# A change to a kernel

A Trainium2 kernel in raw Bass. Each change is traced through the code before it is run; then its result is given, and at the end why.

## The inputs

From the reference program:

~~~python
D_MODEL = 2048
BATCH = 1
SEQ = 256
DEPTH = 1
N_MIXERS = 2
N_META = 16
CONV_WIDTH = 31
HEAD_DIM = 64
N_HEADS = D_MODEL // HEAD_DIM
N_KV_HEADS = N_HEADS // 8
GROUP = N_HEADS // N_KV_HEADS
WINDOW = 128
BLOCK = 128
N_BUCKETS = 32
MAX_DISTANCE = 128
D_FF = ((8 * D_MODEL + 3 * 256 - 1) // (3 * 256)) * 256
QKV_WIDTH = (N_HEADS + 2 * N_KV_HEADS) * HEAD_DIM
RMS_EPS = 1e-6
LN_EPS = 1e-5
NEG_INF = -1e30
CHUNK = 64
CONV_WIDTH_2 = 1024
CONV_K = 3
SGU_WIDTH = 1024
SGU_HEADS = 8
SGU_HEAD_DIM = SGU_WIDTH // SGU_HEADS
SGU_BLOCK = 128
N_BRANCH = 2
IN_COLS = 3 * CONV_WIDTH_2 + 2 * SGU_WIDTH + N_BRANCH * D_MODEL
N_GROUPS = 4
EXPERTS_PER_GROUP = 4
N_EXPERTS = N_GROUPS * EXPERTS_PER_GROUP
TOP_K_INNER = 2
D_EXPERT = D_MODEL // 4
EPS = 1e-6
_drawn_inputs = setup_inputs
def setup_inputs(seed=0):
    out = dict(first_inputs(seed))
    for name, value in second_inputs(seed + 1).items():
        if name != "x":
            out[name + "_2"] = value
    return out
def setup_inputs(seed=0):
    import zlib
    import numpy as np
    out = dict(_drawn_inputs(seed))
    spreads = {}
    factors = {'norm_ffn_post': 3.191,
     'norm_mix_g_2': 3.529,
     'sgu_ln_g_2': 8.0,
     'sgu_ln_b_2': 29.941,
     'sgu_b_s_2': 6.987,
     'norm_ffn_g_2': 4.716,
     'b_router_group_2': 4.571,
     'b_router_expert_2': 64.0,
     'norm_final_g_2': 7.892}
    for name, (base, spread) in spreads.items():
        noise = np.random.default_rng([zlib.crc32(name.encode()), seed]).standard_normal(out[name].shape)
        drawn = base * np.exp(spread * noise) if base else spread * noise
        out[name] = jnp.asarray(drawn.astype(out[name].dtype))
    for name, factor in factors.items():
        out[name] = (out[name] * factor).astype(out[name].dtype)
    return out
~~~

## The kernel

This version passes the check below. Parts that the changes do not touch are left out, as marked.

~~~python
from contextlib import ExitStack, contextmanager
import concourse.bass as bass
from concourse import mybir
ALU = mybir.AluOpType
ACT = mybir.ActivationFunctionType
AX_X = mybir.AxisListType.X
F32 = mybir.dt.float32
F32R = mybir.dt.float32r
BF16 = mybir.dt.bfloat16
I32 = mybir.dt.int32
P = 128
PANEL = 2048
RING = 4
SLOTS = 6
BANK = 512
ds = bass.ds
class Tally:
    def __init__(self, sem):
        self.sem, self.base, self.k = sem, 0, 0
    def mark(self, instruction):
        instruction.then_inc(self.sem, 1)
        self.k += 1
    def wait(self, eng, back=0):
        eng.wait_ge(self.sem, self.base + (self.k - back))
@contextmanager
def rounds(eng, count, *counted):
    before = [t.k for t, _ in counted]
# ... lines 28 to 42 left out
):
    D = x.shape[2]
    T = x.shape[1]
# ... lines 46 to 48 left out
    TOK = T // P
    NC = D // BANK
# ... lines 51 to 55 left out
    CW = conv_w_2.shape[2]
    CT = CW // P
    SW = sgu_ln_g_2.shape[1]
# ... lines 59 to 65 left out
    ET = DE // P
# ... lines 67 to 69 left out
    assert T == 2 * P and D == PANEL and SW == HEADS * P and SBLK == P and PAD >= 0 and CW == SW
    A = 0
    B = A + 2 * KT
    C = B + KT
    DN = C + 2 * FT
    ZV = DN + FT
    CH = ZV + 8
    BG = CH + 2 * CT
    U = BG + CT
    GT = U + CT
    UP = GT + 2 * KT
    G = UP + 2 * CT
    MOE = G + KT
# ... lines 83 to 89 stand in the diff
    F_END = F_UP + 4 * CT
    ctx = ExitStack()
    with ctx:
        arena_at = -(-nc.sbuf_base // 32) * 32
        def sb(name, shape, dt=F32):
            return ctx.enter_context(nc.sbuf_tensor(name, shape, dt))
        def sem(name):
            return ctx.enter_context(nc.semaphore(name))
        BIG = FT * T
        big = sb("big", [P, BIG])
        MR = 2 * KT * P + 2 * D + 2 * P + 2 * P + 2 * 2 * ET * P
        moe_r = nc.alloc_sbuf_tensor_at("moe_r", [P, MR], F32R, offset=arena_at)
        moe_f = nc.alloc_sbuf_tensor_at("moe_f", [P, BIG - MR], F32, offset=arena_at + 4 * MR)
        raw = sb("raw", [P, RING, PANEL])
        whi = sb("whi", [P, 2, PANEL], F32R)
        wlo = sb("wlo", [P, 2, PANEL], F32R)
        xT = sb("xT", [P, KT * 2 * TM], F32R)
        h = sb("h", [P, TOK, D])
        tmp = sb("tmp", [P, TOK, D])
        gB = sb("gB", [P, D])
# ... lines 110 to 112 left out
        ones = sb("ones", [P, P])
# ... lines 114 to 120 left out
        zrow = sb("zrow", [1, BANK], BF16)
        ps = ctx.enter_context(nc.psum_tensor("ps", [P, 8, BANK], F32))
# ... lines 123 to 130 left out
        cv = big[:, conv_at:conv_at + KT * T].rearrange("p (k c) -> p k c", k=KT)
# ... lines 132 to 143 left out
        xs = wk[:, 2 * T:5 * T].rearrange("p (s c) -> p s c", s=3)
        sg = wk[:, 5 * T:7 * T].rearrange("p (s c) -> p s c", s=2)
        sgA = wk[:, 0:2 * TM].rearrange("p (s c) -> p s c", s=2)
        meanb, rstdb = wk[:, 0:T], wk[:, T:2 * T]
# ... lines 148 to 153 left out
        osq = [tmp[:, 1, 2 * DE:2 * DE + BANK], tmp[:, 1, 2 * DE + BANK:2 * DE + 2 * BANK], wk[:, BANK:2 * BANK], wk[:, 2 * BANK:3 * BANK]]
        INFO, INFOS = 96, 100
        S_at = 2 * KT * P + 2 * D
        Sel = moe_r[:, S_at:S_at + 2 * P].rearrange("p (t c) -> p t c", t=TOK)
        hT_at = S_at + 4 * P
        hT, hT_last = (moe_r[:, hT_at + b * 2 * ET * P:hT_at + (b + 1) * 2 * ET * P].rearrange("p (o k c) -> p o k c", o=2, k=ET)
                       for b in range(2))
        iota = moe_f[:, 0:P]
        tok_rows = tmp[:, 0, :]
        gsl = tmp[:, 1, 0:DE]
        hid = tmp[:, 1, DE:2 * DE]
        V_PRE, V_BIN, V_BDW, V_LG, V_LB, V_FPRE, V_MIX2 = 0, 16, 48, 64, 80, 96, 112
        V_DW = P
        V_CW2 = 5 * P
        V_FG2 = V_CW2 + 3 * CT
# ... lines 169 to 175 stand in the diff
        negK = big[:, sq_at + 2 * T:sq_at + 3 * T]
        assert sq_at + 3 * T <= BIG
# ... lines 178 to 183 stand in the diff
        RS2, BIAS2 = 52, 54
        rsB = (tmp[:, 0, 0:T], big[:, pext_at + 2 * (T + 2):pext_at + 2 * (T + 2) + T])
        rs_d = tmp[:, 1, 0:T].rearrange("p (t c) -> p t c", t=TOK)
        assert pext_at + 2 * (T + 2) + T <= BIG
        usq_scr = big[:, 0:8 * BANK].rearrange("p (b c) -> p b c", b=8)
        x_d = tmp[:, 0, 0:T].rearrange("p (t c) -> p t c", t=TOK)
        meta_d = tmp[0:META, 0, T:T + META]
        FIRST_ROWS, FIRST_TURN = (4, 5, 6, 7), (3, 1, 2, 4)
        OHG = TOK * (GROUPS + EXPERTS) + 2 + 2 * 4 * TOK
        GATE = OHG + 4 * 4 * TOK
        assert MOE % RING == 0 and (3 * ET) % SLOTS == 0 and JOB % SLOTS == 0
        def expert_raw(s):
            return raw[:, s % SLOTS, :] if s % SLOTS < RING else more_raw[:, s % SLOTS - RING, :]
        def expert_whi(s):
            return whi[:, s % 3, :] if s % 3 < 2 else third[:, 0, :]
# ... lines 199 to 203 left out
        hi_ready = sem("hi_ready")
        lo_pool = sem("lo_pool")
        lo_ready = sem("lo_ready")
        mm_done = sem("mm_done")
# ... lines 208 to 214 left out
        gain_in = sem("gain_in")
# ... lines 216 to 220 left out
        ws_ready = sem("ws_ready")
# ... lines 222 to 233 left out
        pe_taps = sem("pe_taps")
        prod_ready = sem("prod_ready")
        pool_conv = sem("pool_conv")
        shift_sum = sem("shift_sum")
        shift_ready = sem("shift_ready")
        recentred = sem("recentred")
        biasK_ready = sem("biasK_ready")
        biasK_read = sem("biasK_read")
        sq_ready = sem("sq_ready")
        prod_added = sem("prod_added")
        acc_clear = sem("acc_clear")
        sq_added = sem("sq_added")
        last_prod = sem("last_prod")
        last_pool = sem("last_pool")
# ... lines 248 to 253 stand in the diff
        open_done = sem("open_done")
        act_hi = sem("act_hi")
        act_lo = sem("act_lo")
        tok_done = sem("tok_done")
        post_done = sem("post_done")
        feat_half = sem("feat_half")
        feat_free = sem("feat_free")
        sig_c = sem("sig_c")
        hid_ready = sem("hid_ready")
        vsq = sem("vsq")
        varg = sem("varg")
# ... lines 265 to 336 left out
        dve_own = sem("dve_own")
# ... lines 338 to 343 left out
        def _(sp):
            def panel(n, s, src, rows, first=False):
                slot = s % RING
                if not first:
                    if isinstance(n, int) and n + s - RING < B:
                        sp.wait_ge(lo_pool, n + s - RING + 1)
                    else:
                        sp.wait_ge(lo_ready, n + (s - RING - B + 1))
                dst = raw[:, slot, :].rearrange("p (k c) -> p k c", c=rows)
                sp.dma_start(dst, src).then_inc(raw_in[slot], 16)
# ... lines 354 to 374 left out
            with sp.Fori(1, B // 4) as r:
                n = r * 4
                for s in range(4):
# ... lines 378 to 381 left out
                    sp.dma_start(dst, columns(w_in, n * (P // 2) + (g * D + m * P))).then_inc(raw_in[slot], 16)
# ... lines 383 to 400 left out
            with sp.Fori(0, (8) // 4) as r:
                j = r * 4
                for s in range(4):
                    src = w_in_2[0, ds((j + s) * (2 * P), 2 * P), 3 * CW + SW:3 * CW + 2 * SW]
# ... lines 405 to 425 left out
            def expert_panel(n, s, src, width, first=False):
                if first and s < RING:
                    sp.wait_ge(lo_ready, n + (s - RING - B + 1))
                elif first and s < SLOTS:
                    sp.wait_ge(mm_done, G)
                else:
                    sp.wait_ge(lo_ready, n + (s - SLOTS - B + 1))
                sp.dma_start(expert_raw(s).rearrange("p (k c) -> p k c", c=width), src).then_inc(raw_in[s % SLOTS], 16)
            def expert_in(w, n, s0, e, first=False):
                for q in range(4):
                    src = w[ds(e * D + q * (ET * P), ET * P), :].rearrange("(a p k) f -> p a (k f)", a=1, p=P)
# ... lines 437 to 460 left out
        def _(pool):
            own = Tally(pool_own)
            own.mark(pool.memset(ident[:, :], 0.0))
            pool.memset(ones[:, :], 1.0).then_inc(ones_ready, 1)
            pool.memset(zrow[:, :], 0.0).then_inc(ones_ready, 1)
            own.wait(pool)
# ... lines 467 to 472 left out
            def panel_lo(g, s):
                pool.wait_ge(hi_ready, g * 4 + (s + 1))
                pool.tensor_tensor(wlo[:, s % 2, :], raw[:, s, :], whi[:, s % 2, :], ALU.subtract).then_inc(lo_pool, 1)
# ... lines 476 to 481 left out
            def join_prods(g, back):
                pool.wait_ge(prod_ready, g * 4 + (4 - 4 * back))
                pool.tensor_tensor(prods[0], prods[0], prods[1], ALU.add).then_inc(prod_added, 1)
            def add_prod(g, back):
                pool.wait_ge(conv_done, g * 2 + (2 - 2 * back))
                pool.wait_ge(prod_added, g + (1 - back))
                x = pair_of(g, back)
                pool.tensor_tensor(x, x, pair3(prods[0]), ALU.add).then_inc(pool_conv, 1)
            def recentre(p):
# ... lines 491 to 493 left out
                pool.tensor_tensor(x, x, negK.rearrange("p (a c) -> p a c", a=1).to_broadcast([P, 2, T]), ALU.add).then_inc(recentred, 1)
            def add_sq(g, back):
# ... lines 496 to 500 left out
                pool.tensor_tensor(sq_acc, sq_acc, sq_buf, ALU.add).then_inc(sq_added, 1)
# ... lines 502 to 509 left out
            pool.dma_start(gB[:, :], conv_b_out.to_broadcast([P, D])).then_inc(gain_in, 16)
# ... lines 511 to 525 left out
            with pool.Fori(4, PAIRS) as g:
                panel_lo(g, 0)
                join_prods(g, 2)
                panel_lo(g, 1)
                add_prod(g, 2)
                panel_lo(g, 2)
                add_sq(g, 3)
                panel_lo(g, 3)
            def join_last(i):
                pool.wait_ge(last_prod, 2 * i + 2)
                if i > 1:
                    pool.wait_ge(last_pool, i - 1)
                pool.tensor_tensor(last_prods[0], last_prods[0], last_prods[i], ALU.add).then_inc(last_pool, 1)
            join_prods(PAIRS, 2)
            add_sq(PAIRS, 3)
# ... lines 541 to 547 stand in the diff
            pool.wait_ge(open_done, 1)
            pool.dma_start(gB[:, :], norm_mix_post.to_broadcast([P, D])).then_inc(gain_in, 16)
            def lo(n, s, added):
                pool.wait_ge(add_done, added)
                pool.wait_ge(hi_ready, n + s + 1)
                pool.tensor_tensor(wlo[:, s, :], raw[:, s, :], whi[:, s, :], ALU.subtract).then_inc(lo_pool, 1)
            lo(C, 0, 8)
            lo(C, 1, 8)
            pool.wait_ge(post_done, 8)
            pool.dma_start(gB[:, :], norm_ffn_post.to_broadcast([P, D])).then_inc(gain_in, 16)
            lo(ZV, 0, 16)
            lo(ZV, 1, 16)
            pool.wait_ge(post_done, 16)
            pool.dma_start(gB[:, 0:SW], sgu_ln_g_2.to_broadcast([P, SW])).then_inc(gain_in, 16)
            pool.dma_start(gB[:, SW:2 * SW], sgu_ln_b_2.to_broadcast([P, SW])).then_inc(gain_in, 16)
            pool.wait_ge(v_ready, 2)
            pool.dma_start(gB[:, :], norm_ffn_g_2.to_broadcast([P, D])).then_inc(gain_in, 16)
# ... lines 565 to 571 left out
            own.wait(pool)
            pool.affine_select(out=wsT[:, 0, :], in_=wsT[:, 0, :], compare_op=ALU.is_gt, fill=0.0, base=0,
                               pattern=[[1, P]], channel_multiplier=-1).then_inc(tri_ready, 1)
            pool.wait_ge(mm_done, G)
            pool.iota(iota.bitcast(I32), pattern=[[1, P]], base=1, channel_multiplier=0).then_inc(tri_ready, 1)
            pool.iota(sti[:, 3:3 + TOK], pattern=[[-P, TOK]], base=2 * T, channel_multiplier=-1).then_inc(tri_ready, 1)
            for s in range(2):
                pool.wait_ge(add_done, 16 + NC * (s + 1))
                pool.dma_start(h_rows[s * P:(s + 1) * P, :], h[:, s, :]).then_inc(rows_saved, 16)
                pool.wait_ge(hi_ready, MOE + s + 1)
                pool.tensor_tensor(wlo[:, s, :], raw[:, s, :], whi[:, s, :], ALU.subtract).then_inc(lo_pool, 1)
            pool.wait_ge(gath_done, NC)
            pool.dma_start(gF, norm_final_g_2.rearrange("(a d) -> a d", a=1).to_broadcast([P, D])).then_inc(final_in, 16)
# ... lines 585 to 605 left out
        def _(a):
            own = Tally(act_own)
            fn = nc.scalar.activation
            def hi(n, s):
                if not (isinstance(n, int) and n + s < 2):
                    a.wait_ge(mm_done, n + (s - 1))
                a.wait_ge(raw_in[s % RING], n * 4 + (16 * (s // RING) + 16))
                fn(whi[:, s % 2, :], raw[:, s % RING, :], ACT.Copy).then_inc(hi_ready, 1)
            def expert_hi(n, s, r):
                if isinstance(n, int) and n == MOE and s == 2:
                    a.wait_ge(gath_done, NC)
                else:
                    a.wait_ge(whi_used, n + (s - 2 - MOE))
                    a.wait_ge(lo_ready, n + (s - 2 - B))
                a.wait_ge(raw_in[s % SLOTS], expert_landed(s, r))
                fn(expert_whi(s), expert_raw(s), ACT.Copy).then_inc(hi_ready, 1)
            def root(src, dst, scale, eps):
                fn(dst, src, ACT.Sqrt, bias=eps, scale=scale).then_inc(root_ready, 1)
# ... lines 624 to 628 left out
            a.dma_start(gB[0:META, :], meta_tokens).then_inc(meta_in, 16)
# ... lines 630 to 642 left out
            for k in range(KT):
# ... lines 644 to 648 left out
                fn(xTA[:, k, 0:TM], ps[:, k % 4, 0:TM], ACT.Copy,
                   scale=vcol[:, V_PRE + k:V_PRE + k + 1]).then_inc(xhi_ready, 1)
# ... lines 651 to 673 left out
            def pair_bias(g):
                if isinstance(g, int) and g == 2:
                    a.wait_ge(shift_sum, 1)
                    fn(negK, ps[:, 0, 0:T], ACT.Copy, scale=-1.0 / (2 * P)).then_inc(shift_ready, 1)
                    a.wait_ge(shift_ready, 1)
                else:
                    a.wait_ge(biasK_read, g - 2)
                for m in range(2):
                    fn(biasK[:, m, :], negK, ACT.Identity, bias=vcol[:, ds(g * 2 + (V_BDW + m), 1)]).then_inc(biasK_ready, 1)
            def a_group(g, tasks=()):
                for s in range(4):
# ... lines 685 to 688 left out
                    if s % 2:
                        fn(sgA[:, m, :], ps[:, 4 + s, 0:TM], ACT.Sigmoid,
                           bias=vcol[:, ds(g * 2 + (V_BIN + KT + m), 1)]).then_inc(sig_a, 1)
# ... lines 692 to 695 left out
            def diagonals(first, count):
                for i in range(first, first + count):
                    m, q = divmod(i, PE_LAST)
                    fn(diag[:, i, :], ident[:, :], ACT.Copy,
                       scale=tap_col(PAIRS, 1, m, TAPS - PE_LAST + q)).then_inc(diag_ready, 1)
# ... lines 701 to 722 left out
            pair_sq(PAIRS, 3)
            for i in range(POOL_LAST):
                if i == 3:
                    a.wait_ge(pool_conv, PAIRS - 1)
                if i == 1:
                    a.wait_ge(ws_turned, 1)
                    for b in range(2):
                        fn(wsT[:, 4 * b:4 * b + 4, :].rearrange("p h i -> p (h i)"), ps[:, 4 + b, :], ACT.Copy).then_inc(ws_ready, 1)
                for m in range(2):
                    a.wait_ge(glu_done, PAIRS * 2 + m + 1)
                    fn(last_prods[i][:, m * T:(m + 1) * T], pair_u(PAIRS, 1, m, DVE_LAST + i), ACT.Copy,
# ... lines 734 to 739 stand in the diff
                a.wait_ge(conv_done, 2 * PAIRS - 1 + m)
                fn(sq_buf[:, m * T:(m + 1) * T], cv[:, 2 * PAIRS - 2 + m, :], ACT.Square).then_inc(sq_ready, 1)
            a.wait_ge(ln_var, 1)
            root(rstdb, rstdb, 1.0, st[:, LN_EPS_AT:LN_EPS_AT + 1])
            fn(st[:, WARM + 4:WARM + 5], st[:, EPS_AT:EPS_AT + 1], ACT.Sigmoid)
            def silu_tile(j, s):
                a.wait_ge(z_ready, j + (s + 1))
                a.wait_ge(u_ready, j + (s - 1 + 2))
                fn(sg[:, s % 2, :], xs[:, s % 2, :], ACT.Sigmoid).then_inc(zs_ready, 1)
            def split_act(src, step, s, panel, ready=None):
                if ready is not None:
                    a.wait_ge(ready[0], ready[1])
                if panel is not None:
                    a.wait_ge(mm_done, panel - 1)
                fn(act[:, s % 2, 0, :], src, ACT.Copy).then_inc(act_hi, 1)
            def tile_of(v, j, s):
# ... lines 756 to 764 stand in the diff
                for s in range(4):
                    if not (last and s >= 2):
                        hi(j + B, s + 2)
                    if not (last and s >= 2):
                        split_act(xs[:, s % 2, :], S_B, s, None, (u_ready, j + (s + 3 + 2)))
                    if not last:
                        silu_tile(j, s + 4)
            with a.Fori(0, (KT - 4) // 4) as r:
                j = r * 4
                b_group(j)
            b_group(KT - 4, last=True)
            def post(q, n):
                warm(q)
                for b in range(TOK * NC):
                    if b < TOK * NC - 1:
                        a.wait_ge(tok_done, 7 * q + b + 1)
                    else:
                        a.wait_ge(mm_done, n)
# ... lines 783 to 789 left out
            def row_squares(q, t):
                a.wait_ge(add_done, 8 * q + NC * (t + 1))
                fn(tmp[:, t, :], h[:, t, :], ACT.Square, accum_out=st[:, SS + t:SS + t + 1]).then_inc(ssq_ready, 1)
# ... lines 793 to 796 left out
            def pre(ssq_at, added):
                for t in range(TOK):
                    a.wait_ge(add_done, added - 4 * (TOK - 1 - t))
                    fn(tmp[:, t, :], h[:, t, :], ACT.Square, accum_out=st[:, SS + t:SS + t + 1]).then_inc(ssq_ready, 1)
                    a.wait_ge(ssq_ready, ssq_at + t + 1)
                    root(st[:, SS + t:SS + t + 1], st[:, RT + t:RT + t + 1], 1.0 / D, st[:, EPS_AT:EPS_AT + 1])
            def turn(count, gain, bank, n, panels):
                for k in range(KT):
# ... lines 805 to 808 left out
                    fn(xT5[:, k, 0:T], ps[:, b, k % 2 * T:k % 2 * T + T], ACT.Copy,
                       scale=vcol[:, gain + k:gain + k + 1]).then_inc(xhi_ready, 1)
# ... lines 811 to 816 left out
            def half(f, s, bank):
                a.wait_ge(feat_free, f + (s + 4 - 1))
                fn(t1[:, s % 2, :], ps[:, bank, T:2 * T], ACT.Copy).then_inc(feat_half, 1)
            def c_group(g, first=False):
                for s in range(4):
                    a.wait_ge(mm_done, g * 4 + (C + s + 1))
# ... lines 823 to 825 left out
                    if s % 2:
                        a.wait_ge(feat_free, g * 4 + (F_C + s + 4))
                        a.wait_ge(hid_ready, g * 2 + (s // 2 + 2 - 1))
                        fn(sg[:, s // 2, :], xs[:, s // 2, :], ACT.Sigmoid).then_inc(sig_c, 1)
# ... lines 830 to 835 left out
            def rows(n0, src, step, count, ready):
# ... lines 837 to 841 left out
                a.wait_ge(ready[0], ready[1])
# ... lines 843 to 858 left out
            def v_sigmoids(bs):
                for b in bs:
                    a.wait_ge(varg, b + 1)
                    fn(vscr[:, b * BANK:(b + 1) * BANK], vscr[:, b * BANK:(b + 1) * BANK], ACT.Sigmoid).then_inc(vsig, 1)
            def halves(n0, f0, j, first=False):
                for s in range(4):
                    a.wait_ge(mm_done, j + (n0 + s + 1))
# ... lines 866 to 877 left out
            with a.Fori(0, (CT) // 4) as r:
                j = r * 4
                for s in range(4):
                    f = F_E + U - CH
                    a.wait_ge(mm_done, j + (U + s + 1))
# ... lines 883 to 885 left out
                    fn(sg[:, s % 2, :], xs[:, s % 2, :], ACT.Square).then_inc(usq, 1)
                    a.wait_ge(uarg, j + (s + 1))
                    fn(sg[:, s % 2, :], sg[:, s % 2, :], ACT.Sigmoid).then_inc(usig, 1)
            a.sem_inc(gate_ready, 2)
            def gt_group(j, m, last=False):
                for s in range(4):
                    f = F_E + GT - CH
                    a.wait_ge(mm_done, j + (GT + s + 1))
# ... lines 894 to 897 left out
                    fn(tile_of(tiles, j, s), xs[:, s % 2, :], ACT.Sigmoid).then_inc(gate_ready, 1)
# ... lines 899 to 1046 left out
            def job(jb, more=True):
                n = jb * JOB + MOE
                rj = jb * (JOB // SLOTS)
                for s in range(2):
                    a.wait_ge(mm_done, n + (s - 2))
                    a.wait_ge(raw_in[s], expert_landed(s, rj))
                    fn(whi[:, s, :], expert_raw(s), ACT.Copy).then_inc(hi_ready, 1)
# ... lines 1054 to 1069 left out
            for c in range(2):
                a.wait_ge(z_gained, c + 1)
                fn(orow[:, c * BANK:(c + 1) * BANK], tok_rows[:, c * BANK:(c + 1) * BANK], ACT.Copy, scale=st[:, RS:RS + 1]).then_inc(o_done, 1)
        @block.vector
        def _(v):
            own = Tally(dve_own)
            V = nc.vector
            def lo(n, s):
                v.wait_ge(hi_ready, n + (s + 1))
                V.tensor_tensor(wlo[:, s % 2, :], raw[:, s % RING, :], whi[:, s % 2, :], ALU.subtract).then_inc(lo_ready, 1)
            def expert_lo(n, s):
                v.wait_ge(mm_done, n + (s - 2))
                v.wait_ge(hi_ready, n + (s + 1))
                V.tensor_tensor(expert_wlo(s), expert_raw(s), expert_whi(s), ALU.subtract).then_inc(lo_ready, 1)
# ... lines 1084 to 1094 left out
            V.tensor_tensor(tmp[0:META, 1, :], gB[0:META, :], gB[0:META, :], ALU.mult).then_inc(meta_sq, 1)
            v.wait_ge(meta_sq, 1)
            V.reduce_sum(st[0:META, SS + 2:SS + 3], tmp[0:META, 1, :], AX_X).then_inc(meta_sq, 1)
# ... lines 1098 to 1100 left out
            V.reciprocal(st[:, RS:RS + 3], st[:, RT:RT + 3]).then_inc(scale_ready, 1)
# ... lines 1102 to 1105 left out
            for k in range(KT):
                v.wait_ge(xhi_ready, k + 1)
                V.scalar_tensor_tensor(out=xTA[:, k, TM:2 * TM], in0=ps[:, k % 4, 0:TM],
                                       scalar=vcol[:, V_PRE + k:V_PRE + k + 1], in1=xTA[:, k, 0:TM],
                                       op0=ALU.mult, op1=ALU.subtract).then_inc(xlo_ready, 1)
# ... lines 1111 to 1115 left out
            def glu(g, m):
                v.wait_ge(sig_a, g * 2 + (m + 1))
                V.scalar_tensor_tensor(out=uext[:, ds(g * 2 + m, 1), PAD:EXT].rearrange("p a c -> p (a c)"),
                                       in0=ps[:, 4 + 2 * m, 0:TM], scalar=vcol[:, ds(g * 2 + (V_BIN + m), 1)],
                                       in1=sgA[:, m, :], op0=ALU.add, op1=ALU.mult).then_inc(glu_done, 1)
            def conv_pair(g, b, taps, shifted=True, last=False):
                dsts = [cv[:, ds(g * 2 + (2 * b + m), 1), :].rearrange("p a c -> p (a c)") for m in range(2)]
                accs = [ps[:, 1, m * T:(m + 1) * T] for m in range(2)]
                for tap in range(taps):
                    if tap == TAPS // 2 and not last:
                        glu(g + (b + 1), 0)
                    for m in range(2):
                        src = uext[:, ds(g * 2 + (2 * b + m), 1), tap:tap + T].rearrange("p a c -> p (a c)")
                        w = vcol[:, ds(g * 2 + (2 * b + V_DW + tap * KT + m), 1)]
                        if tap == 0:
                            if not (isinstance(g, int) and g + b == 0):
                                v.wait_ge(conv_done, g * 2 + (2 * b + m - 1))
                            v.wait_ge(glu_done, g * 2 + (2 * b + m + 1 + 2))
                            if shifted:
                                v.wait_ge(biasK_ready, g * 2 + (2 * b - 4 + 2))
                                ins = V.scalar_tensor_tensor(out=accs[m], in0=src, scalar=w, in1=biasK[:, m, :], op0=ALU.mult, op1=ALU.add)
                            else:
                                ins = V.tensor_scalar(accs[m], src, w, vcol[:, ds(g * 2 + (2 * b + V_BDW + m), 1)], ALU.mult, ALU.add)
                        else:
                            final = tap == taps - 1 and not last
                            own.wait(v, 0 if final and m else 1)
                            if final:
                                V.scalar_tensor_tensor(out=dsts[m], in0=src, scalar=w, in1=accs[m], op0=ALU.mult, op1=ALU.add).then_inc(conv_done, 1)
                                continue
                            ins = V.scalar_tensor_tensor(out=accs[m], in0=src, scalar=w, in1=accs[m], op0=ALU.mult, op1=ALU.add)
                        own.mark(ins)
                    if tap == 2 and shifted:
                        v.sem_inc(biasK_read, 1)
                if not last:
# ... lines 1150 to 1162 stand in the diff
            conv_pair(0, 1, TAPS - 2, shifted=False)
# ... lines 1164 to 1174 stand in the diff
                t = xs[:, s % 2, :]
                if not (isinstance(j, int) and j + s < 2):
                    v.wait_ge(act_lo, j + (s - 1))
                own.mark(V.tensor_tensor(t, tile_of(cv, j, s), meanb, ALU.subtract))
            def norm_tile(j, s, centred=False):
                t = xs[:, s % 2, :]
                if not centred:
                    norm_mean(j, s)
                own.wait(v)
                own.mark(V.tensor_tensor(t, t, rstdb, ALU.mult))
                own.wait(v)
                gcol = vcol[:, ds(j + (V_LG + s), 1)]
                bcol = vcol[:, ds(j + (V_LB + s), 1)]
                V.tensor_scalar(t, t, gcol, bcol, ALU.mult, ALU.add).then_inc(z_ready, 1)
# ... lines 1189 to 1197 stand in the diff
                V.tensor_tensor(t, t, sg[:, s % 2, :], ALU.mult).then_inc(u_ready, 1)
# ... lines 1199 to 1209 stand in the diff
                norm_tile(0, s)
                silu_tile(0, s)
            def b_group(j, last=False):
                for s in range(4):
                    if not (last and s >= 2):
                        split_act(xs[:, s % 2, :], s, j + (S_B + s + 3))
                    if not last:
                        norm_tile(j, s + 4)
                    if not (last and s >= 2):
                        lo(j + B, s + 2)
                    if not last:
                        silu_tile(j, s + 4)
            v.wait_ge(ws_ready, 2)
            V.memset(wsT[HALF:P, :, 0:HALF], 0.0).then_inc(ws_ready, 1)
# ... lines 1224 to 1226 left out
            def post(q, gain):
                def gained(b):
                    v.wait_ge(ssq_ready, 2 + 10 * q + b + 1)
                    t, c = divmod(b, NC)
                    V.tensor_tensor(tmp[:, t, c * BANK:(c + 1) * BANK], ps[:, b, :],
                                    gB[:, c * BANK:(c + 1) * BANK], ALU.mult).then_inc(post_done, 1)
                def added(t):
                    v.wait_ge(root_ready, 2 + 4 * q + t + 1)
                    own.mark(V.reciprocal(st[:, RS + t:RS + t + 1], st[:, RT + t:RT + t + 1]))
                    own.wait(v)
                    v.wait_ge(post_done, 8 * q + NC * (t + 1))
                    for c in range(NC):
                        hc = h[:, t, c * BANK:(c + 1) * BANK]
                        V.scalar_tensor_tensor(out=hc, in0=tmp[:, t, c * BANK:(c + 1) * BANK], scalar=st[:, RS + t:RS + t + 1],
                                               in1=hc, op0=ALU.mult, op1=ALU.add).then_inc(add_done, 1)
                v.wait_ge(gain_in, gain)
# ... lines 1243 to 1252 left out
            def row_scales(q):
                for t in range(TOK):
                    v.wait_ge(root_ready, 2 + 4 * q + 2 + t + 1)
                    V.reciprocal(st[:, RS2 + t:RS2 + t + 1], st[:, RT + t:RT + t + 1]).then_inc(rs_ready, 1)
# ... lines 1257 to 1262 left out
            def pool_lo(count):
                v.wait_ge(lo_pool, count)
                v.sem_inc(lo_ready, 1)
# ... lines 1266 to 1268 left out
            def pre(ssq_at, root_at, gain=None):
                for t in range(TOK):
# ... lines 1271 to 1273 left out
                    own.wait(v)
                    if gain is None:
                        V.tensor_scalar(tmp[:, t, :], h[:, t, :], st[:, RS + t:RS + t + 1], None, ALU.mult).then_inc(xn_ready, 1)
                    else:
                        v.wait_ge(gain_in, gain)
                        V.scalar_tensor_tensor(out=tmp[:, t, :], in0=h[:, t, :], scalar=st[:, RS + t:RS + t + 1],
                                               in1=gB[:, :], op0=ALU.mult, op1=ALU.mult).then_inc(xn_ready, 1)
            def turn(count, gain, bank):
                for k in range(KT):
                    v.wait_ge(xhi_ready, KT * count + k + 1 + (k + 1) % 2)
                    b = bank + k // 2 % 4
                    V.scalar_tensor_tensor(out=xT5[:, k, T:2 * T], in0=ps[:, b, k % 2 * T:k % 2 * T + T],
                                           scalar=vcol[:, gain + k:gain + k + 1], in1=xT5[:, k, 0:T],
                                           op0=ALU.mult, op1=ALU.subtract).then_inc(xlo_ready, 1)
# ... lines 1288 to 1298 left out
            own.wait(v)
            def joined(f, s, bank, dst, scaled=None):
                v.wait_ge(feat_half, f + (s + 1))
                ins = V.tensor_tensor(dst, ps[:, bank, 0:T], t1[:, s % 2, :], ALU.add)
                if scaled is not None:
                    own.mark(ins)
                    own.wait(v)
                    ins = V.tensor_tensor(dst, dst, rsB[scaled], ALU.mult)
                ins.then_inc(feat_free, 1)
            def c_group(g, first=False):
                for s in range(4):
# ... lines 1310 to 1314 left out
                    if s % 2:
                        v.wait_ge(sig_c, g * 2 + (s // 2 + 1))
                        own.mark(V.tensor_tensor(sg[:, s // 2, :], sg[:, s // 2, :], xs[:, s // 2, :], ALU.mult))
                        own.wait(v)
                        v.wait_ge(feat_free, g * 4 + (F_C + s + 5))
                        V.tensor_tensor(tile_of(tiles, g * 2, s // 2), sg[:, s // 2, :], xs[:, 2, :], ALU.mult).then_inc(hid_ready, 1)
# ... lines 1321 to 1779 left out
            def job(jb, more=True):
# ... lines 1781 to 1783 left out
                v.wait_ge(mm_done, n)
# ... lines 1785 to 1798 left out
            for c in range(NC):
                if c < NC - 1:
                    v.wait_ge(y_full, jobs * (NC - 1) + c + 1)
                else:
                    v.wait_ge(mm_done, jobs * JOB + MOE)
# ... lines 1804 to 1814 left out
        def _(pe):
# ... lines 1816 to 1832 left out
            def lo_products(slot):
# ... lines 1834 to 1837 left out
                i.then_inc(mm_done, 1)
            LAG = 4
            pe.wait_ge(vec_ready, 1)
            for k in range(KT):
# ... lines 1842 to 1850 left out
                if k == LAG:
                    pe.wait_ge(hi_ready, 1)
                if k >= LAG:
                    hi_products(k - LAG, 0)
            pe.wait_ge(hi_ready, 2)
# ... lines 1856 to 1874 left out
            OPEN_W = 16
            def open_bank(bank, width=OPEN_W):
                return mm(ps[:, bank, 0:width], zrow[:, 0:P], zrow[:, 0:width], start=True, stop=True)
            def a_group(g, first=False, between=None):
                for s in range(2 if first else 0, 4):
# ... lines 1880 to 1882 left out
                    pe.wait_ge(hi_ready, g * 4 + (s + 1))
# ... lines 1884 to 1889 left out
                    i.then_inc(mm_done, 1)
# ... lines 1891 to 1900 left out
            with pe.Fori(3, PAIRS) as g:
                a_group(g)
            pe.wait_ge(ws_in, 16)
            pe.wait_ge(glu_done, 2 * PAIRS + 1)
            for hd in range(HEADS):
                t = tr(ps[:, 4 + hd // 4, (hd % 4) * P:(hd % 4 + 1) * P], wst[:, hd, :], ident[:, :])
            t.then_inc(ws_turned, 1)
            def last_taps(m):
                pe.wait_ge(glu_done, 2 * PAIRS + m + 1)
                for q in range(PE_LAST):
                    tap = TAPS - PE_LAST + q
                    pe.wait_ge(diag_ready, m * PE_LAST + q + 1)
                    i = mm(ps[:, 2, m * T:(m + 1) * T], diag[:, m * PE_LAST + q, :], uext[:, 2 * PAIRS - 2 + m, tap:tap + T],
                           start=(q == 0), stop=(q == PE_LAST - 1))
                i.then_inc(pe_taps, 1)
            def bias_bank(bank):
                c = bank % NC
                return mm(ps[:, bank, :], ident[:, :], gB[:, c * BANK:(c + 1) * BANK], start=True, stop=True)
            def column_sum(half, src):
                return mm(ps[:, 7, half * T:(half + 1) * T], ones[:, :], src, start=False, stop=True, skip_group_check=True)
# ... lines 1921 to 1926 stand in the diff
                for m in range(2):
                    column_sum(0, cv[:, 2 * p + m, :])
# ... lines 1929 to 1951 stand in the diff
                def all_banks(part, w):
                    for t in range(TOK):
                        for c in range(NC):
                            i = mm(ps[:, t * NC + c, :], act[:, s % 2, part, t * P:(t + 1) * P],
                                   w[:, s % 2, c * BANK:(c + 1) * BANK], start=False, stop=True, skip_group_check=True)
                    return i
                all_banks(0, whi)
                pe.wait_ge(act_lo, step)
                all_banks(1, whi)
                pe.wait_ge(lo_ready, n + (s + 1 - B))
                all_banks(0, wlo).then_inc(mm_done, 1)
            def last_row_pair(n, step, between=None):
                def part(s, o, w, t, chunks):
                    for c in chunks:
                        i = mm(ps[:, t * NC + c, :], act[:, s % 2, o, t * P:(t + 1) * P],
                               w[:, s % 2, c * BANK:(c + 1) * BANK], start=False, stop=True, skip_group_check=True)
                    return i
                for s in (2, 3):
                    pe.wait_ge(hi_ready, n + (s + 1))
                    pe.wait_ge(act_hi, step + s + 1)
                    part(s, 0, whi, 0, range(NC))
                    pe.wait_ge(act_lo, step + s + 1)
                    part(s, 1, whi, 0, range(NC))
                    pe.wait_ge(lo_ready, n + (s + 1 - B))
# ... lines 1976 to 1979 left out
                for c in range(NC):
                    for s in (2, 3):
# ... lines 1982 to 1984 left out
                        if s == 2 and c == NC - 1:
                            i.then_inc(mm_done, 1)
                    i.then_inc(mm_done if c == NC - 1 else tok_done, 1)
                    if between:
                        between(c)
            def first_row_panel(n, step, free):
                pe.wait_ge(hi_ready, n + 1)
                pe.wait_ge(act_hi, step)
                pe.wait_ge(act_lo, step)
                for t in range(TOK):
                    if t:
                        pe.wait_ge(feat_free, free)
                        for b in range(NC, 2 * NC):
                            open_bank(b)
                    for o, w in ((0, whi), (1, whi), (0, wlo)):
                        if w is wlo and t == 0:
                            pe.wait_ge(lo_ready, n + 1 - B)
                        for c in range(NC):
                            i = mm(ps[:, t * NC + c, :], act[:, 0, o, t * P:(t + 1) * P],
                                   w[:, 0, c * BANK:(c + 1) * BANK], start=False, stop=True, skip_group_check=True)
                i.then_inc(mm_done, 1)
# ... lines 2006 to 2014 stand in the diff
                for s in range(2):
                    row_panel(n0 + count - 4, s, step + count - 4 + s + 1)
                last_row_pair(n0 + count - 4, step + count - 4, between)
            row_stage(B, S_B, KT)
            def turn_rows_of(q, i, bank, halves=range(TOK)):
                for t in halves:
                    pe.wait_ge(add_done, 8 * q + NC * t + (NC if t == 0 else i // 2 + 1))
                    for k in range(2):
                        at = (2 * i + k) * P
                        ins = tr(ps[:, bank + i % 4, k * T + t * P:k * T + (t + 1) * P], h[:, t, at:at + P], ident[:, :])
                if 1 in halves:
                    ins.then_inc(turned, 2)
            def keep_clock(count, n):
                pe.wait_ge(post_done, 8 * count - 4)
                for _ in range(n):
# ... lines 2030 to 2039 left out
            def feature_panel(n, s, f, bank, k0=0, count=KT, part=0, width=P, arrival=None, both=both_halves, high=high_half):
                pe.wait_ge(feat_free, f)
                if part == 0:
                    pe.wait_ge(hi_ready, n + (s + 1))
# ... lines 2044 to 2050 left out
                if part == 0:
                    pe.wait_ge(lo_ready, n + (s + 1 - B))
# ... lines 2053 to 2057 left out
            def feature_stage(n0, f0, count, first=0):
                for s in range(first, first and 4):
                    feature_panel(n0, s, f0 + s + 1, 4 + s).then_inc(mm_done, 1)
                    if s == first:
                        scale_rows(1, 0)
                with pe.Fori(1 if first else 0, (count) // 4) as r:
                    j = r * 4
                    for s in range(4):
                        feature_panel(j + n0, s, j + (f0 + s + 1), 4 + s).then_inc(mm_done, 1)
# ... lines 2067 to 2076 left out
            pe.wait_ge(hi_ready, C + 1)
# ... lines 2078 to 2082 left out
            pe.wait_ge(hi_ready, C + 2)
# ... lines 2084 to 2087 left out
            for s in range(2):
# ... lines 2089 to 2094 left out
                i.then_inc(mm_done, 1)
# ... lines 2096 to 2105 left out
            for q in range(8):
# ... lines 2107 to 2120 left out
                pe.wait_ge(hi_ready, ZV + q + 1)
# ... lines 2122 to 2129 left out
                else:
                    pe.wait_ge(lo_ready, ZV + q + 1 - B)
                banks(0, wlo).then_inc(mm_done, 1)
# ... lines 2133 to 2138 left out
            pe.wait_ge(ws_ready, 3)
# ... lines 2140 to 2400 left out
~~~

## The check

Each version is built for the chip and then run in the instruction-level simulator with its race detector on. The run must end, and the outputs must be finite and agree with the reference within bounds. A version can fail by a data race, a semaphore race, a deadlock, NaN or inf, wrong values, a read of memory that it has not written, or a refusal by the build. The simulator fills memory that was never written with NaN and refuses most reads of bytes that still belong to an earlier tile. The race detector takes semaphore waits and drains, with what follows from them, as order. Queue order serves between TensorE's matmuls and transposes, except in the row-tile case below; on another engine it does not order a compute instruction's write after an earlier compute instruction's read, whatever the distance. It also counts as data races, when nothing orders them, two engines on one PSUM bank and 32-partition quadrant, reads included; two matmuls from different row tiles of one tiling mode into one bank and quadrant; and two Pool instructions in which different Q7 cores both read or both write the same 16 partitions, the cores being counted from each operand's start partition. A wait on an engine's compute instruction covers its earlier compute instructions. Most reads of SBUF or PSUM bytes last written under another tensor's name are refused, padding included.

## Change 1, to the kernel above

~~~diff
--- before.py
+++ after.py
@@ -83,7 +83,7 @@
     JOB = 3 * PER * ET
     S_B, S_D, S_G = 0, KT, KT + FT
     PAIRS = KT // 2
-    POOL_LAST, PE_LAST = 5, 9
+    POOL_LAST, PE_LAST = 6, 9
     DVE_LAST = TAPS - POOL_LAST - PE_LAST
     F_C, F_E = 0, 2 * FT
     F_UP = F_E + (UP - CH)
@@ -169,7 +169,7 @@
         vcol = vT[:, :, :].rearrange("p r c -> p (r c)")
         diag = tmp[:, :, :].rearrange("p t (k c) -> p (t k) c", c=P)
         sq_acc = tmp[:, 1, 3 * BANK:4 * BANK]
-        assert 2 * PE_LAST * P <= D + 2 * BANK
+        assert 2 * PE_LAST * P <= D + BANK
         biasK = ps[:, 0, 0:2 * T].rearrange("p (m c) -> p m c", m=2)
         sq_at = stage_at + 6 * P + HEADS * P
         sq_buf = big[:, sq_at:sq_at + 2 * T]
@@ -178,6 +178,7 @@
         wst_flat = big[:, stage_at + 6 * P:stage_at + 6 * P + HEADS * P]
         prods = [wk[:, 2 * TM:2 * TM + 2 * T], wk[:, 2 * TM + 2 * T:2 * TM + 4 * T]]
         last_prods = [big[:, stage_at:stage_at + 2 * T], wst_flat[:, 0:2 * T], wst_flat[:, 2 * T:4 * T]] + prods
+        last_prods += [tmp[:, 1, BANK:2 * BANK], tmp[:, 1, 2 * BANK:3 * BANK]]
         assert 2 * TM + 4 * T <= 7 * T
         SSQ, SS, RT, RS, MV, BN, SLOTW = 0, 8, 12, 16, 20, 24, 48
         EPS_AT, LN_EPS_AT, WARM = 88, 89, 90
@@ -248,6 +249,14 @@
         ln_var = sem("ln_var")
         conv_done = sem("conv_done")
         sums_done = sem("sums_done")
+        mean_sum = sem("mean_sum")
+        banks_open = sem("banks_open")
+        bias_set = sem("bias_set")
+        z_half = sem("z_half")
+        sig_half = sem("sig_half")
+        u_half = sem("u_half")
+        hi_half = sem("hi_half")
+        lo_half = sem("lo_half")
         z_ready = sem("z_ready")
         zs_ready = sem("zs_ready")
         u_ready = sem("u_ready")
@@ -541,7 +550,7 @@
             add_prod(PAIRS, 2)
             join_last(1)
             add_sq(PAIRS, 2)
-            for i in range(2, POOL_LAST):
+            for i in range(2, POOL_LAST + 1):
                 join_last(i)
             pool.wait_ge(hi_ready, B + 1)
             pool.tensor_tensor(wlo[:, 0, :], raw[:, 0, :], whi[:, 0, :], ALU.subtract).then_inc(lo_ready, 1)
@@ -734,6 +743,13 @@
                        scale=tap_col(PAIRS, 1, m, DVE_LAST + i)).then_inc(last_prod, 1)
                 if i == 2:
                     pair_sq(PAIRS, 2)
+            a.wait_ge(pe_taps, 2)
+            fn(last_prods[POOL_LAST], ps[:, 2, 0:2 * T], ACT.Copy).then_inc(last_prod, 2)
+            a.wait_ge(gain_in, 16)
+            a.wait_ge(banks_open, 1)
+            for bank in (3, 6, 4, 5, 0):
+                c = bank % NC
+                fn(ps[:, bank, :], gB[:, c * BANK:(c + 1) * BANK], ACT.Copy).then_inc(bias_set, 1)
             warm(3)
             a.wait_ge(sq_added, PAIRS - 1)
             for m in range(2):
@@ -756,9 +772,17 @@
                 if isinstance(j, int):
                     return v[:, j + s, :]
                 return v[:, ds(j + s, 1), :].rearrange("p a c -> p (a c)")
-            for s in range(2):
-                silu_tile(0, s)
-                split_act(xs[:, s, :], S_B, s, B + s, (u_ready, s + 1 + 2))
+            a.wait_ge(z_half, 1)
+            fn(sg[:, 0, 0:P], xs[:, 0, 0:P], ACT.Sigmoid).then_inc(sig_half, 1)
+            a.wait_ge(u_half, 1)
+            a.wait_ge(mm_done, B - 1)
+            fn(act[:, 0, 0, 0:P], xs[:, 0, 0:P], ACT.Copy).then_inc(hi_half, 1)
+            a.wait_ge(z_ready, 1)
+            fn(sg[:, 0, P:T], xs[:, 0, P:T], ACT.Sigmoid).then_inc(zs_ready, 1)
+            silu_tile(0, 1)
+            a.wait_ge(u_ready, 1 + 2)
+            fn(act[:, 0, 0, P:T], xs[:, 0, P:T], ACT.Copy).then_inc(act_hi, 1)
+            split_act(xs[:, 1, :], S_B, 1, B + 1, (u_ready, 2 + 2))
             for s in (2, 3):
                 silu_tile(0, s)
             def b_group(j, last=False):
@@ -1150,13 +1174,9 @@
                     glu(g + (b + 1), 1)
                 else:
                     own.wait(v)
-                    v.wait_ge(last_pool, POOL_LAST - 1)
+                    v.wait_ge(last_pool, POOL_LAST)
                     for m in range(2):
-                        own.mark(V.tensor_tensor(dsts[m], accs[m], last_prods[0][:, m * T:(m + 1) * T], ALU.add))
-                    for m in range(2):
-                        own.wait(v, 1 - m)
-                        v.wait_ge(pe_taps, 2)
-                        V.tensor_tensor(dsts[m], dsts[m], ps[:, 2, m * T:(m + 1) * T], ALU.add).then_inc(conv_done, 1)
+                        V.tensor_tensor(dsts[m], accs[m], last_prods[0][:, m * T:(m + 1) * T], ALU.add).then_inc(conv_done, 1)
             glu(0, 0)
             glu(0, 1)
             conv_pair(0, 0, TAPS - 2, shifted=False)
@@ -1164,11 +1184,12 @@
             with rounds(v, PAIRS - 3, (own, 2 * (TAPS - 3))) as g:
                 conv_pair(g, 2, TAPS - 2)
             conv_pair(0, PAIRS - 1, DVE_LAST, last=True)
-            v.wait_ge(sums_done, 1)
+            v.wait_ge(mean_sum, 1)
             own.mark(V.tensor_scalar(meanb, ps[:, 7, 0:T], 1.0 / D, None, ALU.mult))
             own.wait(v)
             own.mark(V.tensor_tensor(xs[:, 2, :], meanb, meanb, ALU.mult))
             own.wait(v)
+            v.wait_ge(sums_done, 1)
             V.scalar_tensor_tensor(out=rstdb, in0=ps[:, 7, T:2 * T], scalar=1.0 / D, in1=xs[:, 2, :],
                                    op0=ALU.mult, op1=ALU.subtract).then_inc(ln_var, 1)
             def norm_mean(j, s):
@@ -1189,9 +1210,24 @@
             norm_mean(0, 0)
             norm_mean(0, 1)
             v.wait_ge(root_ready, 2)
-            own.mark(V.reciprocal(rstdb, rstdb))
-            own.wait(v)
             v.sem_inc(u_ready, 2)
+            xs_half = [xs[:, 0, t * P:(t + 1) * P] for t in range(TOK)]
+            rstd_half = [rstdb[:, t * P:(t + 1) * P] for t in range(TOK)]
+            def half_inverse(t):
+                own.mark(V.reciprocal(rstd_half[t], rstd_half[t]))
+            def half_norm(t, ready):
+                own.wait(v)
+                own.mark(V.tensor_tensor(xs_half[t], xs_half[t], rstd_half[t], ALU.mult))
+                own.wait(v)
+                V.tensor_scalar(xs_half[t], xs_half[t], vcol[:, V_LG:V_LG + 1], vcol[:, V_LB:V_LB + 1], ALU.mult, ALU.add).then_inc(ready, 1)
+            half_inverse(0)
+            half_norm(0, z_half)
+            half_inverse(1)
+            v.wait_ge(sig_half, 1)
+            V.tensor_tensor(xs_half[0], xs_half[0], sg[:, 0, 0:P], ALU.mult).then_inc(u_half, 1)
+            half_norm(1, z_ready)
+            v.wait_ge(hi_half, 1)
+            V.tensor_tensor(act[:, 0, 1, 0:P], xs_half[0], act[:, 0, 0, 0:P], ALU.subtract).then_inc(lo_half, 1)
             def silu_tile(j, s):
                 v.wait_ge(zs_ready, j + (s + 1))
                 t = xs[:, s % 2, :]
@@ -1199,11 +1235,13 @@
             def split_act(src, s, count):
                 v.wait_ge(act_hi, count)
                 V.tensor_tensor(act[:, s % 2, 1, :], src, act[:, s % 2, 0, :], ALU.subtract).then_inc(act_lo, 1)
-            for s in range(2):
-                norm_tile(0, s, centred=True)
-            for s in range(2):
-                silu_tile(0, s)
-                split_act(xs[:, s, :], s, S_B + s + 1)
+            norm_tile(0, 1, centred=True)
+            v.wait_ge(zs_ready, 1)
+            V.tensor_tensor(xs_half[1], xs_half[1], sg[:, 0, P:T], ALU.mult).then_inc(u_ready, 1)
+            silu_tile(0, 1)
+            v.wait_ge(act_hi, S_B + 1)
+            V.tensor_tensor(act[:, 0, 1, P:T], xs_half[1], act[:, 0, 0, P:T], ALU.subtract).then_inc(act_lo, 1)
+            split_act(xs[:, 1, :], 1, S_B + 2)
             v.wait_ge(lo_ready, 1)
             lo(B, 1)
             for s in (2, 3):
@@ -1921,6 +1959,13 @@
             last_taps(0)
             last_taps(1)
             open_bank(7)
+            open_bank(3, BANK)
+            open_bank(6, BANK)
+            pe.wait_ge(ws_ready, 2)
+            open_bank(4, BANK)
+            open_bank(5, BANK)
+            pe.wait_ge(biasK_read, PAIRS - 2)
+            open_bank(0, BANK).then_inc(banks_open, 1)
             pe.wait_ge(recentred, 2)
             for p in range(PAIRS - 1):
                 pe.wait_ge(pool_conv, p + 1)
@@ -1929,23 +1974,35 @@
             pe.wait_ge(sq_added, PAIRS - 1)
             for m in range(2):
                 column_sum(1, sq_acc[:, m * T:(m + 1) * T])
-            pe.wait_ge(gain_in, 16)
-            bias_bank(6)
             for m in range(2):
                 pe.wait_ge(conv_done, 2 * PAIRS - 1 + m)
-                column_sum(0, cv[:, 2 * PAIRS - 2 + m, :])
+                i = column_sum(0, cv[:, 2 * PAIRS - 2 + m, :])
+            i.then_inc(mean_sum, 1)
             for m in range(2):
                 pe.wait_ge(sq_ready, PAIRS + m)
                 i = column_sum(1, sq_buf[:, m * T:(m + 1) * T])
             i.then_inc(sums_done, 1)
-            pe.wait_ge(ws_ready, 2)
-            pe.wait_ge(biasK_read, PAIRS - 2)
-            for bank in (1, 2, 3, 4, 5, 0):
-                bias_bank(bank)
+            pe.wait_ge(gain_in, 16)
+            bias_bank(1)
+            pe.wait_ge(last_prod, 2 * POOL_LAST + 2)
+            bias_bank(2)
             pe.wait_ge(ln_var, 1)
             bias_bank(7).then_inc(open_done, 1)
-            for _ in range(1):
-                mm(ps[:, 7, :], zrow[:, 0:P], zrow[:, :], start=False, stop=True, skip_group_check=True)
+            def split_row_panel():
+                pe.wait_ge(hi_ready, B + 1)
+                pe.wait_ge(bias_set, 5)
+                for t in range(TOK):
+                    for o, w in ((0, whi), (1, whi), (0, wlo)):
+                        if w is wlo:
+                            pe.wait_ge(lo_ready, 1)
+                        elif t == 0:
+                            pe.wait_ge(lo_half if o else hi_half, 1)
+                        else:
+                            pe.wait_ge(act_lo if o else act_hi, S_B + 1)
+                        for c in range(NC):
+                            i = mm(ps[:, t * NC + c, :], act[:, 0, o, t * P:(t + 1) * P],
+                                   w[:, 0, c * BANK:(c + 1) * BANK], start=False, stop=True, skip_group_check=True)
+                i.then_inc(mm_done, 1)
             def row_panel(n, s, step):
                 pe.wait_ge(hi_ready, n + (s + 1))
                 pe.wait_ge(act_hi, step)
@@ -2006,9 +2063,11 @@
             def row_stage(n0, step, count, between=None, free=None):
                 if free is not None:
                     first_row_panel(n0, step + 1, free)
-                    for s in range(1, 4):
-                        row_panel(n0, s, step + s + 1)
-                with pe.Fori(0 if free is None else 1, (count - 4) // 4) as r:
+                else:
+                    split_row_panel()
+                for s in range(1, 4):
+                    row_panel(n0, s, step + s + 1)
+                with pe.Fori(1, (count - 4) // 4) as r:
                     j = r * 4
                     for s in range(4):
                         row_panel(j + n0, s, j + (step + s + 1))
~~~

### Trace

1. Hunks in order.
- `POOL_LAST` 5 to 6, so `DVE_LAST` drops by one.
- The `diag` assert tightens to `D + BANK`.
- `last_prods` gains `tmp[:, 1, 512:1024]` and `tmp[:, 1, 1024:1536]`.
- Eight new semaphores.
- Pool: `join_last` runs to `POOL_LAST`.
- ACT: copies bank 2 into `last_prods[6]`, then writes `gB` into banks 3, 6, 4, 5, 0.
- ACT: tile 0 of stage B is split in halves.
- DVE: last pair waits `last_pool >= 6`; the bank 2 add and its `pe_taps` wait go.
- DVE: the mean waits `mean_sum`; the `sums_done` wait moves down to the `rstdb` instruction.
- DVE: half-wise reciprocal, norm, silu, split.
- PE: `open_bank` on 3, 6, 4, 5, 0; `mean_sum`; `bias_bank` on 1, 2, 7 only; `split_row_panel`; `row_stage` reshaped.

2. Numbers. D = 2048, KT = 16, PAIRS = 8, T = 256, NC = 4, TAPS = 31, DVE_LAST = 31 − 6 − 9 = 16. Taps: DVE 0..15, ACT products 16..21, PE 22..30; all 31 are covered. The assert holds: 2·9·128 = 2304 ≤ 2560. `diag` covers flat columns 0..2303 of `tmp`; `last_prods[5]` is flat 2560..3071, `[6]` 3072..3583, `sq_acc` 3584..4095. No overlap. An earlier use of those columns in the left-out lines is not printed.

3. `last_prod` and `last_pool`. The ACT loop i = 0..5 gives 12 increments, the bank 2 copy adds 2: 14. `join_last(1)` waits 4, `join_last(5)` waits 12 and `last_pool >= 4`, `join_last(6)` waits 14 and `last_pool >= 5`. Six joins give `last_pool` = 6, which DVE awaits. PE waits `2 * POOL_LAST + 2` = 14 before `bias_bank(2)`, so ACT's read of bank 2 is over. `a.wait_ge(pe_taps, 2)` orders that read after both `last_taps`. `last_prods[5]` and `[6]` are written whole under the name `tmp` before Pool reads them. The counts agree.

4. Is there a cycle around `banks_open`? PE reaches `open_bank(4)` after `ws_ready >= 2`, given by ACT at i == 1 after `ws_turned`, which PE gave earlier. `biasK_read >= 6` comes from DVE at tap 2 of the last pair: five rounds plus one. Neither depends on `bias_set` or `banks_open`. ACT then waits `sq_added >= 7`; Pool's `add_sq(PAIRS, 2)` stands before `join_last(2)` and needs `pair_sq(PAIRS, 2)` at i == 2, ahead of the new block. No cycle.

5. Who else touches the opened banks? Bank 4 and 5: ACT's `wsT` copies end at `ws_ready >= 2`; `glu` reads banks 4 and 6, and PE has waited `glu_done >= 2 * PAIRS + 2` in `last_taps(1)`. Bank 0: `biasK` is read at tap 0 of the last pair. `v.sem_inc(biasK_read, 1)` follows tap 2, whose `own.wait(v, 1)` covers both tap 0 instructions. Bank 1: `bias_bank(1)` comes after `conv_done >= 16`, which sits on the last DVE reads of `accs`. A late use of bank 3 is not printed.

6. Written-bits for the ACT-seeded banks. The Trainium skill, "PSUM — Partial Sum Buffer", states that ScalarE writes leave the bits alone, and that a matmul without the start flag adds where the bit is set. `open_bank(b, BANK)` writes all 512 columns with M = 128 and `start=True`, so every bit is set. ACT's fp32 copy follows `banks_open >= 1`; the `start=False` matmuls follow `bias_set >= 5` and add onto the bias. Chunks: bank 3→3, 6→2, 4→0, 5→1, 0→0, as in `bias_bank`. The values are right.

7. `gB` reuse. Pool overwrites `gB` after `open_done >= 1`, on `bias_bank(7)`, after `ln_var >= 1`. Are ACT's five reads of `gB` covered? `ln_var` follows `sums_done`, which follows `sq_ready >= 9`, set by ACT squares issued after the copies. A wait on an engine's compute instruction covers its earlier compute instructions, so this closes.

8. Bank 7. PE's last writes, in order:
- `column_sum(0, cv[:, 14 + m, :])` into `ps[:, 7, 0:256]`, the second carrying `mean_sum`;
- `pe.wait_ge(sq_ready, 8)`, then `column_sum(1, sq_buf[:, 0:256])` into `ps[:, 7, 256:512]`;
- `pe.wait_ge(sq_ready, 9)`, then the second, carrying `sums_done`.

DVE: `v.wait_ge(mean_sum, 1)`, then `V.tensor_scalar(meanb, ps[:, 7, 0:T], ...)`, which reads bank 7 on all 128 partitions. `v.wait_ge(sums_done, 1)` now stands two instructions later.

9. Does anything order that read against the two `column_sum(1, sq_buf…)` matmuls?
- Read after the writes: `mean_sum` sits on a matmul issued before them, so it covers only earlier matmuls. DVE's other waits there are on its own tally.
- Writes after the read: PE waits only on `sq_ready` 8 and 9. ACT's squares wait on `sq_added >= 7` and `conv_done >= 15, 16`. `conv_done` 16 comes from DVE's `dsts[1]` add, issued before the mean read, so it says nothing of that read. `sq_added` comes from Pool before the last joins. The read marks only `dve_own`, which no PE or ACT line waits on.

The columns are disjoint (0..255 against 256..511), but bank and quadrants are the same. The Trainium skill, "PSUM — Partial Sum Buffer", states that a different address in one bank and quadrant still collides, and the check counts two engines on one bank and quadrant as a data race. The DVE read and the PE writes of bank 7 are unordered on every schedule. This is a race.

10. The halves, briefly. DVE: `half_inverse(0)`, `half_norm(0)` gives `z_half`; ACT's sigmoid gives `sig_half`; DVE's product gives `u_half`; ACT's copy gives `hi_half`; DVE gives `lo_half`. `half_norm(1)` gives `z_ready` 1, `norm_tile(0, 1)` gives 2, and its `own.wait(v)` covers both reciprocals. `zs_ready` 1 comes from the second-half sigmoid, 2 from `silu_tile(0, 1)`. `u_ready` runs 2, 3, 4; ACT waits 3 and 4. `act_hi` and `act_lo` reach 1 on the second half, covering the first half on the same engine. ACT's writes of `sg` follow `z_half`, after `root_ready >= 2`. No further fault shows here.

11. `row_stage(B, S_B, 16)`: panel 0 split, 1..3 static, `Fori(1, 3)` gives 4..11, then 12, 13 and the last pair: 16 panels. `split_row_panel` is fixed to B; any other caller without `free` would be in left-out lines. For t = 0 banks 0..3 follow `bias_bank(1)`, `(2)` in PE queue order.

12. Weighing. The build should accept every new operand: ACT fp32 writes to PSUM, one PSUM input per DVE instruction. No deadlock stands before the LayerNorm statistics. The one fault found is the unordered pair on bank 7, DVE's mean read against PE's square sums, with no semaphore path in either direction. The run is expected to stop there with a PSUM bank conflict reported as a data race.

Verdict before the run: it fails with a data race (chance of passing: 6 in 100).

### Result

The version failed with a data race.

~~~text
PsumBankConflict: PSUM bank conflict (core 0): DVE READ(ps) and the earlier PE WRITE(ps) both use PSUM bank 7, partitions 0-31, and nothing orders them: the earlier instruction is PE instruction #1698 and engine DVE is only synchronized with PE instructions through #1696.
Prior Instruction I-9280 :  PE Matmult wait:S[sq_ready]>=9 out=[dt.float32@ps_set+3840:[[4096, 128], [1, 256]]] in=[dt.float32@big_set+10752:[[11264, 128], [1, 256]], dt.float32@ones_set:[[128, 128], [1, 128]]] start_tensor_calc=False stop_tensor_calc=True tile_size=(128, 128) tile_position=(0, 0)  update:S[sums_done]++1
Current Instruction I-5443 : DVE TensorScalarPtr wait:S[mean_sum]>=1 out=[dt.float32@wk_set:[[1792, 128], [1, 256]]] in=[dt.float32@ps_set+3584:[[4096, 128], [1, 256]], 0.00048828125] op0=AluOpType.mult reverse0=False op1=AluOpType.bypass reverse1=False apply_transpose=False is_tensor_scalar_addr=False is_scalar_tensor_tensor=False is_tensor_tensor_scan=False negate_second_output=False  update:S[dve_own]++1
  F
~~~

## Trying a fix

Step 9 already found this fault. The message's DVE read, waiting `mean_sum` >= 1, is the `meanb` instruction; PE #1698, waiting `sq_ready` >= 9 and updating `sums_done`, is the second square sum. DVE is synchronized only through #1696. PE needs a signal that the bank 7 read is over.

~~~diff
--- before.py
+++ after.py
@@ -251,4 +251,5 @@
         sums_done = sem("sums_done")
         mean_sum = sem("mean_sum")
+        mean_read = sem("mean_read")
         banks_open = sem("banks_open")
         bias_set = sem("bias_set")
@@ -1188,4 +1189,5 @@
             own.mark(V.tensor_scalar(meanb, ps[:, 7, 0:T], 1.0 / D, None, ALU.mult))
             own.wait(v)
+            v.sem_inc(mean_read, 1)
             own.mark(V.tensor_tensor(xs[:, 2, :], meanb, meanb, ALU.mult))
             own.wait(v)
@@ -1979,4 +1981,5 @@
                 i = column_sum(0, cv[:, 2 * PAIRS - 2 + m, :])
             i.then_inc(mean_sum, 1)
+            pe.wait_ge(mean_read, 1)
             for m in range(2):
                 pe.wait_ge(sq_ready, PAIRS + m)
~~~

`mean_read` is raised after DVE's own wait on the `meanb` instruction, and PE awaits it before both square sums; `sums_done` orders the later DVE read. DVE's mean needs only the earlier `mean_sum`, so no cycle arises, and the early mean stays. One more semaphore is needed, and no tally count moves. The main risk is a second fault that the first hid in the half-tile code or in left-out uses of bank 3 and `act`; the printed waits there agree. Chance of passing: 85 in 100.

The patched version passed the check.

The pass confirms that the wait on `mean_read` separates the `meanb` read from both square sums, and no second fault showed; the patched version was not run on a chip. It cures the fault: the increment follows DVE's wait on the read. The early mean stays, but the read no longer overlaps the square sums. Waiting for `sums_done` before `meanb` would also do, at the cost of the early mean.

## Why change 1 failed

The rule comes from the message and from the Trainium skill, "PSUM — Partial Sum Buffer": two engines on one bank and quadrant collide even at disjoint columns. Before the change, `v.wait_ge(sums_done, 1)` stood ahead of the mean read and covered both square sums. By that page, a chip overlapping the two accesses would raise the collision error and could hand DVE a wrong mean (not run).

The trace in hindsight. Steps 8 and 9 decided it, and they hold. The failing run settles step 12's expectation that the build accepts the new operands and that no deadlock comes before the statistics. Left-out lines stood behind step 2 (earlier use of the `tmp` columns), step 5 (late use of bank 3) and step 11 (other callers of `row_stage`). The patched version leaves all three as the change made them, and its pass shows no fault there under the check.

To carry over. When one wait is split so that an engine can start earlier on part of a PSUM result, list the matmuls issued after the new increment and check that none writes the bank and quadrant being read, unless it waits for that read or the read waits for it; disjoint columns of one bank and quadrant do not separate two engines.
